# Two-layer conditioned trunk: gated MLP, retention, sparse attention and feed-forward

A Trainium2 kernel in Tile, and a series of changes to it. Each change is traced through the code, then its result is given.

The kernel runs L = 2 layers over 512 tokens of width 1024, held in the resident tile XA as four row blocks X[t]. Each layer projects into a spatially gated MLP branch, a retention branch and an attention branch with compressed, selected and window parts, then adds the output projection and a feed-forward block to X with layer norms. Most large products use operands split into high and low F32R parts, so mm3 issues three TensorE matmuls per product into the eight PSUM banks of tag "ps". VectorE and ScalarE drain the banks; with GpSimd they form softmaxes and norms, and write SBUF tiles that share slots by tag, such as "p", "big" and "t2". Tile orders dependent accesses to each tile and hands a slot on after its last access, while Python generators interleave the branches in the code.

## The inputs

The reference program's inputs, by name, type and shape:

~~~text
x: float32 [1, 512, 1024]
c: float32 [1, 1024]
w_ada: float32 [2, 1024, 6144]
b_ada: float32 [2, 6144]
w_in: float32 [2, 1024, 2840]
a_ln_g: float32 [2, 4, 64]
a_ln_b: float32 [2, 4, 64]
a_ws: float32 [2, 4, 128, 128]
a_bs: float32 [2, 4, 128]
b_gn_g: float32 [2, 4, 64]
b_gn_b: float32 [2, 4, 64]
c_pos_k: float32 [2, 32, 64]
c_w1_k: float32 [2, 2048, 64]
c_w2_k: float32 [2, 64, 64]
c_pos_v: float32 [2, 32, 64]
c_w1_v: float32 [2, 2048, 64]
c_w2_v: float32 [2, 64, 64]
w_out: float32 [2, 1024, 1024]
ln1_g: float32 [2, 1024]
ln1_b: float32 [2, 1024]
w_up: float32 [2, 1024, 5632]
conv_w: float32 [2, 3, 5632]
conv_b: float32 [2, 5632]
w_down: float32 [2, 2816, 1024]
ln2_g: float32 [2, 1024]
ln2_b: float32 [2, 1024]
~~~

## The kernel

This version passes the check below. Parts that the changes do not touch are left out, as marked.

~~~python
import math
from contextlib import ExitStack
import numpy as np
import concourse.bass as bass
import concourse.tile as tile
from concourse import mybir
from concourse._compat import with_exitstack
F32 = mybir.dt.float32
F32R = mybir.dt.float32r
BF16 = mybir.dt.bfloat16
AF = mybir.ActivationFunctionType
OP = mybir.AluOpType
AX = mybir.AxisListType
P = 128
S = 512
D = 1024
NT = S // P
KD = D // P
L = 2
HD = 64
IN_COLS = 2840
DFF = 2816
NFF = DFF // P
EPS = 1e-5
ALPHA = (2 * L) ** 0.25
NEG = -1e30
NCMP = 31
PB = 5
C_ZA, C_QB, C_KB, C_VB, C_GB = 0, 512, 768, 1024, 1280
C_QC, C_KCM, C_VCM, C_KSL, C_VSL, C_KWN, C_VWN = 1536, 2048, 2176, 2304, 2432, 2560, 2688
_TABS = [("ident", P), ("cs", NT * 64), ("zx", 8), ("cdec", 2),
         ("m01", 32), ("gmask", P), ("vm", 2), ("cmask", P), ("mcmp", S)]
TAB = {}
# ... lines 34 to 37 left out
NTAB = _o
UNDO = [float(np.exp(-P * np.log1p(-np.exp2(-5.0 - h)))) for h in range(4)]
KTAB = TAB["cmask"][0]
def _tables():
    t = np.zeros((P, NTAB), np.float32)
    def put(name, a):
        a0, a1 = TAB[name]
        t[:, a0:a1] = np.asarray(a, np.float32).reshape(P, a1 - a0)
# ... lines 46 to 70 left out
class Weights:
    AHEAD = 2
    on_pool = ("rq", "rk", "rv", "rg", "wo")
    def __init__(self, nc, pool, jobs):
        self.nc, self.pool, self.jobs = nc, pool, jobs
        self.i = 0
        self.raw = {}
        self.parts = {}
        self.slots = {}
    def load(self, i):
        if i >= len(self.jobs) or i in self.raw or i in self.parts:
            return
        t = self.pool.tile([P, 1024], F32, tag="wraw", name="wraw", bufs=3)
        for view, src in self.jobs[i][2]:
            self.nc.sync.dma_start(view(t), src)
        self.raw[i] = t
    def split(self, i):
# ... lines 88 to 97 left out
        else:
            hi = self.pool.tile([P, 1024], F32R, tag="whi", name="whi", bufs=3)
            lo = self.pool.tile([P, 1024], F32R, tag="wlo", name="wlo", bufs=3)
# ... lines 101 to 126 left out
def tile_trunk(ctx, tc, I, tab, out, dbg=None, layers=L):
    nc = tc.nc
    V, A, G, T = nc.vector, nc.scalar, nc.gpsimd, nc.tensor
    const = ctx.enter_context(tc.tile_pool(name="const", bufs=1))
    wpool = ctx.enter_context(tc.tile_pool(name="w", bufs=2))
    pool = ctx.enter_context(tc.tile_pool(name="sb", bufs=1))
    psum = ctx.enter_context(tc.tile_pool(name="ps", bufs=8, space=bass.MemoryType.PSUM))
    def ps():
        return psum.tile([P, 512], F32, tag="ps", name="ps")
    def t2(dt=F32):
        return pool.tile([P, 512], dt, tag="t2", name="t2", bufs=4)
    def m4(name):
        return pool.tile([P, 1024], F32, tag="m4", name=name, bufs=5)
    def big(name, dt=F32):
        return pool.tile([P, 13 * P], dt, tag="big", name=name, bufs=4)
    def pt(dt=F32):
        return pool.tile([P, 512], dt, tag="p", name="pt", bufs=PB)
    def hA(name, dt=F32R):
        return pool.tile([P, 4, 512], dt, tag="hA", name=name, bufs=4)
    def hB(name, dt=F32R):
        return pool.tile([P, 4, 512], dt, tag="hB", name=name, bufs=4)
    def h4(name, dt=F32R):
        return pool.tile([P, 2, 512], dt, tag="h4", name=name, bufs=1)
    def load(dst, src):
        tc.keep_in_program_order(nc.sync.dma_start(dst, src))
    def show(name, ap):
        if dbg is not None and name in dbg:
            nc.sync.dma_start(dbg[name], ap)
    def mark(name):
        if dbg is not None and "_mark" in dbg:
            dbg["_mark"](nc, name)
    def sub(o, a, hi):
        V.tensor_tensor(o, a, hi.bitcast(F32), op=OP.subtract)
    jobs = []
    def in_src(l, c0, w):
        return I["w_in"][l].rearrange("(k p) n -> p k n", p=P)[:, :, c0:c0 + w]
    def job_cols(key, l, parts, k0=0, k1=KD):
        tot = sum(w for _, w in parts)
        kk = k1 - k0
        srcs = []
        off = 0
        for c0, w in parts:
            srcs.append((lambda t, off=off, w=w, tot=tot, kk=kk:
                         t[:, :kk * tot].rearrange("p (k n) -> p k n", k=kk)[:, :, off:off + w],
                         in_src(l, c0, w)[:, k0:k1, :]))
            off += w
        jobs.append((key, kk * tot, srcs))
    ADA_RUNS = {0: (0, D), 1: (3 * D, 4 * D), 2: (2 * D, 5 * D)}
    WO_EARLY = 1
    WO_ORDER = ([(cc, h) for h in range(2) for cc in range(WO_EARLY)] +
                [(cc, h) for cc in range(WO_EARLY, 4) for h in range(2)])
    ADA_AT = [n for n in range(4, 60) if n % 8 != 7]
    def ada_jobs(l, bank):
        wa = I["w_ada"][l].rearrange("(p k) n -> p k n", k=KD)
        return [(("ada", l, bank, k, h), "raw", [(lambda t: t[:, :D], wa[:, k, c0:c0 + D])])
                for k in range(KD) for h, c0 in enumerate(ADA_RUNS[bank])] + [None, None]
    def job_tm(key, l, parts):
        for h in range(2):
            job_cols(key + (h,), l, parts, 4 * h, 4 * h + 4)
    def job_rows(key, ap, r0, ncol, c0, nr):
        srcs = [(lambda t: t[:, :nr * ncol].rearrange("p (k n) -> p k n", k=nr),
                 ap[r0:r0 + nr * P, c0:c0 + ncol].rearrange("(k p) n -> p k n", p=P))]
        jobs.append((key, nr * ncol, srcs))
    VGK = ((0, 3), (3, 6), (6, 8))
# ... lines 191 to 226 left out
    cin = const.tile([P, KD], F32, name="cin")
    nc.sync.dma_start(cin, I["c"].rearrange("b (p k) -> p (b k)", k=KD))
    ce = const.tile([P, KD], F32, name="ce")
# ... lines 230 to 233 left out
    tb = const.tile([P, KTAB], F32, name="tb")
    def tabv(name):
        a, b = TAB[name]
        return tb[:, a:b]
# ... lines 238 to 240 left out
    identb = const.tile([P, P], BF16, name="identb")
    cmaskb = const.tile([P, P], BF16, name="cmaskb")
    mcmpb = const.tile([P, S], BF16, name="mcmpb")
    mhalf = const.tile([P, 16], F32, name="mhalf")
    def tables():
        load(tb[:, P:], tab[:, P:KTAB])
        tm_, tm2 = t2()[:, :P], t2()
        load(tm_, tab[:, KTAB:KTAB + P])
        load(tm2, tab[:, KTAB + P:])
        G.tensor_copy(identb, ident)
        G.tensor_copy(cmaskb, tm_)
        G.tensor_copy(mcmpb, tm2)
        G.memset(mhalf, -0.5)
    ones = const.tile([P, 32], F32, name="ones")
    V.memset(ones, 1.0)
    ones_row = const.tile([1, P], F32, name="ones_row")
    V.memset(ones_row, 1.0)
    XA = const.tile([P, NT, D], F32, name="xa")
    X = [XA[:, t, :] for t in range(NT)]
    def bcast_row(dst, src):
        load(dst, src[None, :].to_broadcast([P, src.shape[0]]))
# ... lines 262 to 273 left out
    def ada_dve(l, bank):
        accs = []
        bt = ada_bias(l, bank)
        for c0 in ADA_RUNS[bank]:
            acc = m4("acc")
            accs.append(acc)
            for k in range(KD):
# ... lines 281 to 284 left out
                else:
                    V.scalar_tensor_tensor(acc, raw, ce[:, k:k + 1], acc, op0=OP.mult, op1=OP.add)
                yield
        pm = ps()
        for a in range(4):
            T.matmul(pm[32 * a:32 * a + 32, :], ones, accs[a // 2][:, (a % 2) * 512:(a % 2 + 1) * 512],
                     start=True, stop=True, tile_position=(0, 32 * a))
        yield
        yield from ada_finish(l, bank, pm, bt)
    def ada_bias(l, bank):
        bt = pool.tile([P, 512], F32, tag="adab", name="adab", bufs=1)
        for a in range(4):
            c0 = ADA_RUNS[bank][a // 2] + 512 * (a % 2)
            nc.gpsimd.dma_start(bt[32 * a:32 * a + 32, :], I["b_ada"][l][None, c0:c0 + 512].to_broadcast([32, 512]))
        return bt
    def ada_finish(l, bank, pm, bt):
        ms = pool.tile([P, 512], F32, tag="modg", name="modg", bufs=1) if bank == 2 else bt
        V.tensor_tensor(ms, pm, bt, op=OP.add)
        res = ms
        yield
        if bank != 2:
            pc = ps()
            for j in range(4):
                T.transpose(pc[:, j * P:(j + 1) * P], ms[:, j * P:(j + 1) * P], ident)
            res = pool.tile([P, 2, KD], F32, tag="modc", name="modc", bufs=3)
            V.tensor_copy(res.rearrange("p s (a j) -> p (s a) j", j=4),
                          pc.rearrange("p (j s x) -> p s j x", j=4, s=4)[:, :, :, 0])
            V.tensor_scalar(res[:, 1, :], res[:, 1, :], 1.0, None, op0=OP.add)
        ada_out[l, bank] = res
        yield
    ada_out = {}
    IN_HALVES = 4
    START_AT = 2
    SCALE_POOL = 0
    R_ENG = V
    FILL_RATE = 1.0
    N_ENG, N_ENG2 = V, V
    LAST = 4
    TC, TD, TE = 512, D, 512
    def ada_ahead(l):
        for bank in range(3):
            yield from ada_dve(l, bank)
    def run(g):
        for _ in g:
            pass
    def params(l):
        rows = t2()[:68, :P]
        for j, nm in enumerate(("ln1_g", "ln1_b", "ln2_g", "ln2_b")):
            nc.sync.dma_start(rows[8 * j:8 * j + 8, :], I[nm][l].rearrange("(k p) -> k p", p=P))
        for j, nm in enumerate(("c_pos_k", "c_pos_v")):
            nc.sync.dma_start(rows[32 + 16 * j:48 + 16 * j, :],
                              I[nm][l].rearrange("(m a) d -> m (a d)", a=2))
        nc.sync.dma_start(rows[64:68, :], I["a_bs"][l])
        cw = t2()[:44, :].rearrange("k (w p) -> k w p", w=4)
        nc.sync.dma_start(cw[:, 0:3, :], I["conv_w"][l].rearrange("w (k p) -> k w p", p=P))
        nc.sync.dma_start(cw[:, 3, :], I["conv_b"][l].rearrange("(k p) -> k p", p=P))
        pp = ps()
        T.transpose(pp[:, 0:68], rows, ident[:68, :68])
        for j in range(4):
            T.transpose(pp[:, 68 + 44 * j:112 + 44 * j], cw[:, j, :], ident[:44, :44])
        cols = pool.tile([P, 244], F32, tag="pcol", name="pcol", bufs=1)
        V.tensor_copy(cols, pp[:, :244])
        return dict(ln1g=cols[:, 0:8], ln1b=cols[:, 8:16], ln2g=cols[:, 16:24], ln2b=cols[:, 24:32],
                    pos=[cols[:, 32:48], cols[:, 48:64]], bs=cols[:, 64:68],
                    cw=cols[:, 68:244].rearrange("p (w k) -> p w k", w=4))
    def affine(mc, g=None, b=None):
        ab = pool.tile([P, 2, KD], F32, tag="ab", name="ab", bufs=1)
        if g is None:
            V.tensor_copy(ab[:, 0, :], mc[:, 1, :])
            V.tensor_copy(ab[:, 1, :], mc[:, 0, :])
        else:
            V.tensor_tensor(ab[:, 0, :], mc[:, 1, :], g, op=OP.mult)
            V.tensor_tensor(ab[:, 1, :], mc[:, 1, :], b, op=OP.mult)
            V.tensor_tensor(ab[:, 1, :], ab[:, 1, :], mc[:, 0, :], op=OP.add)
        return ab
    def to_h(t, src, ab, hh, hl):
        for q in range(2):
# ... lines 362 to 366 left out
            for j in range(4):
# ... lines 368 to 371 left out
                else:
                    V.tensor_scalar(o, i, ab[:, 0, c:c + 1], ab[:, 1, c:c + 1], op0=OP.mult, op1=OP.add)
            hi = hh[q].rearrange("p j n -> p (j n)")[:, t * 512:(t + 1) * 512]
            A.copy(hi, h32)
            sub(hl[q].rearrange("p j n -> p (j n)")[:, t * 512:(t + 1) * 512], h32, hi)
    def mm3(o, lh, ll, rh, rl, first, last):
        T.matmul(o, lh, rh, start=first, stop=False)
        T.matmul(o, lh, rl, start=False, stop=False)
        T.matmul(o, ll, rh, start=False, stop=last)
    def hpart(h, k):
        return h[k // 4][:, k % 4, :]
    def htok(h, k, t0, t1):
        j = k % 4
        v = h[k // 4].rearrange("p j n -> p (j n)").rearrange("p (t j n) -> p t j n", t=NT, n=P)
        return v[:, t0, j, :] if t1 == t0 + 1 else v[:, t0:t1, j, :]
    def norm64(x, gt, bt_, eng):
        xg = x.rearrange("p (n d) -> p n d", d=HD)
        ng = 8
        st = pool.tile([P, 4, ng], F32, tag="nst", name="nst", bufs=2)
        V.reduce_sum(st[:, 0, :], xg, axis=AX.X)
        V.tensor_scalar(st[:, 1, :], st[:, 0, :], -1.0 / HD, None, op0=OP.mult)
        V.tensor_tensor(xg, xg, st[:, 1, :, None].to_broadcast([P, ng, HD]), op=OP.add)
        sq = t2()
        A.activation(sq, x, AF.Square)
        V.reduce_sum(st[:, 2, :], sq.rearrange("p (n d) -> p n d", d=HD), axis=AX.X)
        V.tensor_scalar(st[:, 2, :], st[:, 2, :], 1.0 / HD, EPS, op0=OP.mult, op1=OP.add)
        G.tensor_tensor(st[:, 3, :], st[:, 2, :], mhalf[:, :ng], op=OP.pow)
        V.tensor_tensor(xg, xg, st[:, 3, :, None].to_broadcast([P, ng, HD]), op=OP.mult)
        xn = x.rearrange("p (n f) -> p n f", f=256)
        eng.tensor_tensor(xn, xn, gt[:, None, :].to_broadcast([P, 2, 256]), op=OP.mult)
        eng.tensor_tensor(xn, xn, bt_[:, None, :].to_broadcast([P, 2, 256]), op=OP.add)
    def compress_load(l):
        w1 = []
        for nm in ("c_w1_k", "c_w1_v"):
            w = big("w1")[:, :1024].rearrange("p (m e) -> p m e", m=16)
            load(w, I[nm][l].rearrange("(m p) e -> p m e", p=P))
            w1.append(w)
        w2 = pool.tile([P, 2, 256], F32, tag="al", name="cw2", bufs=1)[:64, :, :P]
        load(w2[:, 0, 0:64], I["c_w2_k"][l])
        load(w2[:, 0, 64:128], I["c_w2_k"][l])
        load(w2[:, 1, 0:64], I["c_w2_v"][l])
        return w1, w2
    def compress_in(pk, pos):
        F = big("F")[:, :1024].rearrange("p (h g n m) -> p h g n m", h=2, g=2, n=32)
        for h in range(2):
            for g in range(2):
                for a in range(2):
                    src = pk[64 * g:64 * g + 64, :].rearrange("p (n m a) -> p a n m", n=32, a=2)[:, a]
                    V.tensor_tensor(F[64 * a:64 * a + 64, h, g], src,
                                    pos[64 * a:64 * a + 64, None, 8 * h:8 * h + 8].to_broadcast([64, 32, 8]),
                                    op=OP.add)
        return F
    def compress_mm(F, w1):
        pc = ps()
        for m in range(16):
            h = m // 8
            T.matmul(pc[:64, :62], w1[:, m, :], F[:, h, :, h:h + 31, m % 8], start=(m == 0), stop=(m == 15))
        return pc
    for l in range(layers):
        mark(f"{l}ada")
        if l == 0:
            hh = [hA("hh0"), hA("hh1")]
            hl = [hA("hl0"), hA("hl1")]
        else:
            hh, hl = nxt_h
        def hx(h, k, t0, t1):
            return htok(h, k, t0, t1) if l else hpart(h, k)[:, t0 * P:t1 * P]
        def fm(key, o, part=None, wt=None):
            wt = wt or ws.next(key)
            n0, n1 = (0, 512) if part is None else (256 * part, 256 * part + 256)
            for k in range(KD):
                c = slice(k * P, (k + 1) * P)
                oo = o[:, n0:n1].rearrange("p (t n) -> p t n", n=P) if l else o[:, n0:n1]
                mm3(oo, wt[0][:, c], wt[1][:, c], hx(hh, k, n0 // P, n1 // P), hx(hl, k, n0 // P, n1 // P),
                    k == 0 and n0 == 0, k == KD - 1 and n1 == 512)
            return wt
        def tm(wt, o, t, n, k0, k1, first, last):
            wh, wl = [w[:, :(k1 - k0) * n].rearrange("p (k n) -> p k n", n=n) for w in wt]
            for k in range(k0, k1):
                a, b = hx(hh, k, t, t + 1), hx(hl, k, t, t + 1)
                T.matmul(o, a, wh[:, k - k0, :], start=(first and k == 0), stop=False)
                T.matmul(o, a, wl[:, k - k0, :], start=False, stop=False)
                T.matmul(o, b, wh[:, k - k0, :], start=False, stop=(last and k == KD - 1))
        def tm_all(key, done):
            wts = []
            for tp in range(2):
                bank = ps()
                for h in range(2):
                    if not tp:
                        wts.append(ws.next(key + (h,)))
                    for s_ in range(2):
                        tm(wts[h], bank[:, s_ * 256:(s_ + 1) * 256], 2 * tp + s_, 256, 4 * h, 4 * h + 4,
                           s_ == 0, s_ == 1)
                        if h and s_:
                            done(tp, bank)
                        yield
        mark(f"{l}in")
        Q = [hB("q0"), hB("q1")] if l else None
        def put_q(r, pq):
            qa, qb = Q[0][:, r, :], Q[1][:, r, :]
            A.activation(qa[0:64], pq[0:64], AF.Copy, scale=HD ** -0.5)
            A.activation(qb[64:128], pq[64:128], AF.Copy, scale=HD ** -0.5)
            V.scalar_tensor_tensor(qa[64:128], pq[0:64], HD ** -0.5, qa[0:64].bitcast(F32),
                                   op0=OP.mult, op1=OP.subtract)
            V.scalar_tensor_tensor(qb[0:64], pq[64:128], HD ** -0.5, qb[64:128].bitcast(F32),
                                   op0=OP.mult, op1=OP.subtract)
# ... lines 478 to 500 left out
        else:
            ab = pool.tile([P, 2, KD], F32, tag="ab", name="ab", bufs=1)
# ... lines 503 to 506 left out
            def load_x(k):
                if k < KD:
                    c = slice(k * P, (k + 1) * P)
                    load(XA[:, :, c], xv[:, :, c])
            def load_a(k):
                if k < KD:
                    r = hB("a0", F32).rearrange("p a n -> p (a n)").rearrange("p (k s n) -> p k s n", k=KD, s=2)
                    for k0, k1 in ((0, 4), (4, 8)) if k == 0 else ((0, 8),):
                        for s_ in (1, 0):
                            load(r[:, k0:k1, s_, :], wa[:, k0:k1, s_ * D + k * P:s_ * D + (k + 1) * P])
                    raws[k] = r
            def start_acc(k):
                r = raws.pop(k)
                acc = pt()[:, :256].rearrange("p (s n) -> p s n", s=2)
                for k2 in range(KD):
                    if k2 == 0:
                        V.tensor_scalar(acc, r[:, 0], ce[:, 0:1], None, op0=OP.mult)
                    else:
                        V.scalar_tensor_tensor(acc, r[:, k2], ce[:, k2:k2 + 1], acc, op0=OP.mult, op1=OP.add)
                return acc
# ... lines 527 to 540 left out
            def start_x(k):
                xT[k] = ps()
                for t in range(NT):
                    T.transpose(xT[k][:, t * P:(t + 1) * P], XA[:, t, k * P:(k + 1) * P], ident)
# ... lines 545 to 580 left out
            Q = [hB("q0"), hB("q1")]
            for r in range(4):
                put_q(r, banks[r])
        PC, CS = [], []
        def cmp_scores(kc):
            for g in range(2):
                pc = ps()
                for r in range(4):
                    T.matmul(pc[32 * r:32 * r + 32, :], kc[:, g * 32:(g + 1) * 32], Q[g][:, r, :].bitcast(F32),
                             start=True, stop=True, tile_position=(0, 32 * r))
                CS.append(pool.tile([P, 512], F32, tag="yc", name="cs", bufs=2))
                V.tensor_tensor(CS[g], pc, mcmpb, op=OP.add)
        def cmp_softmax(tp):
            pc = ps()
            for ii in range(2):
                i = 2 * tp + ii
                for g in range(2):
                    T.transpose(pc[:, (2 * ii + g) * P:(2 * ii + g + 1) * P], CS[g][:, i * P:(i + 1) * P], ident)
            p = pt()
            p3 = p.rearrange("p (h n) -> p h n", n=32)
            s3 = pc.rearrange("p (h n) -> p h n", n=32)
            sm = pool.tile([P, 3, 16], F32, tag="csm", name="csm", bufs=2)
            V.reduce_max(sm[:, 0, :], s3, axis=AX.X, negate=True)
            V.tensor_tensor(p3, s3, sm[:, 0, :, None].to_broadcast([P, 16, 32]), op=OP.add)
            A.activation(p, p, AF.Exp)
            V.reduce_sum(sm[:, 1, :], p3, axis=AX.X)
            V.reciprocal(sm[:, 1, :], sm[:, 1, :])
            V.tensor_tensor(sm[:, 2, :].rearrange("p (i h) -> p i h", i=2),
                            sm[:, 1, :].rearrange("p (i h) -> p i h", i=2),
                            gates[:, 2 * tp:2 * tp + 2, :].rearrange("p i (h b) -> p i h b", b=3)[:, :, :, 0],
                            op=OP.mult)
            V.tensor_tensor(p3, p3, sm[:, 2, :, None].to_broadcast([P, 16, 32]), op=OP.mult)
            if tp == 0:
                V.tensor_tensor(p3[:, :8], p3[:, :8], tabv("m01")[:, None, :].to_broadcast([P, 8, 32]), op=OP.mult)
            return p
        def cmp_transpose(tp, p):
            if not PC:
                PC.extend(pool.tile([P, 512], F32, tag="pcT", name="pcT", bufs=2) for _ in range(2))
            pT = ps()
            for ii in range(2):
                for g in range(2):
                    T.transpose(pT[:, (2 * g + ii) * P:(2 * g + ii + 1) * P],
                                p[:, (2 * ii + g) * P:(2 * ii + g + 1) * P], ident)
            for g in range(2):
                A.copy(PC[g][:, tp * 256:(tp + 1) * 256], pT[:, g * 256:(g + 1) * 256])
        U, Vv = m4("U"), m4("Vv")
        for j, (nm, dst) in enumerate((("za0", U), ("za1", Vv))):
            run(tm_all((nm, l), lambda tp, pz, dst=dst: A.activation(
                dst[:, tp * 512:(tp + 1) * 512], pz, AF.Gelu_apprx_tanh)))
            if j == 0:
                hid = t2()[:64, :256].rearrange("p (g r n) -> p g r n", g=2, r=4)
                hk = pool.tile([64, 2, 32], F32, tag="hk", name="hk", bufs=1)
                G.memset(hid, 0.0)
                G.memset(hk, 0.0)
                pc = compress_mm(cmp_ps[0], w1[0])
                A.activation(hk[:, :, 0:31], pc[:64, :62].rearrange("p (g n) -> p g n", g=2), AF.Gelu_apprx_tanh)
                pc = compress_mm(cmp_ps[1], w1[1])
                for g in range(2):
                    A.activation(hid[:, g, :, 0:31],
                                 pc[:64, None, g * 31:(g + 1) * 31].to_broadcast([64, 4, 31]), AF.Gelu_apprx_tanh)
                pc = ps()
                T.matmul(pc[:, 0:64], w2[:, 0, :], hk.rearrange("p g n -> p (g n)"), start=True, stop=True)
                for g in range(2):
                    T.matmul(pc[:, 64 + 64 * g:128 + 64 * g], hid[:, g].rearrange("p r n -> p (r n)"),
                             w2[:, 1, 0:64], start=True, stop=True)
                kc = pool.tile([P, 64], F32, tag="kc", name="kc", bufs=1)
                A.copy(kc, pc[:, 0:64])
                vcs = pool.tile([P, 2, 2, HD], F32, tag="vcs", name="vcs", bufs=1)
                for g in range(2):
                    for s in range(2):
                        V.tensor_scalar(vcs[:, g, s, :], pc[:, 64 + 64 * g:128 + 64 * g],
                                        tabv("vm")[:, s:s + 1], None, op0=OP.mult)
                cmp_scores(kc)
        show(f"u{l}", U)
        VS = h4("vs", F32).rearrange("p b (t n) -> p b t n", t=NT)
        gates = pool.tile([P, NT, 24], F32, tag="gates", name="gates", bufs=1)
        pv = [ps() for _ in range(NT)]
        for k0, k1 in VGK:
            wt = ws.next(("vg", l, k0))
            for t in range(NT):
                tm(wt, pv[t][:, :280], t, 280, k0, k1, True, True)
        for t in range(NT):
            A.copy(VS[:, :, t, :], pv[t][:, :256].rearrange("p (b n) -> p b n", b=2))
            A.activation(gates[:, t, :], pv[t][:, 256:280], AF.Exp, scale=-1.0)
        gf = gates.rearrange("p t n -> p (t n)")
        V.tensor_scalar(gf, gf, 1.0, None, op0=OP.add)
        V.reciprocal(gf, gf)
        def gmlp():
            al = pool.tile([P, 2, 256], F32, tag="al", name="al", bufs=1)
            bcast_row(al[:, 0, :], I["a_ln_g"][l].rearrange("g d -> (g d)"))
            bcast_row(al[:, 1, :], I["a_ln_b"][l].rearrange("g d -> (g d)"))
            aw = t2()
            nc.sync.dma_start(aw.rearrange("p (g s) -> p g s", g=4), I["a_ws"][l].rearrange("g t s -> t g s"))
            for hf in range(2):
                norm64(Vv[:, hf * 512:(hf + 1) * 512], al[:, 0, :], al[:, 1, :], N_ENG)
                yield
            pw = ps()
            for g in range(4):
                T.transpose(pw[:, g * P:(g + 1) * P], aw[:, g * P:(g + 1) * P], ident)
            wT = t2()
            V.tensor_tensor(wT.rearrange("p (g t) -> p g t", g=4), pw.rearrange("p (g t) -> p g t", g=4),
                            tabv("gmask")[:, None, :].to_broadcast([P, 4, P]), op=OP.mult)
            yield
            uv = U.rearrange("p (c g d) -> p g c d", c=NT, g=4)
# ... lines 685 to 692 left out
        KH = hB("kh")
        KL = hB("kl")
# ... lines 695 to 712 left out
        RB = {}
        def retention():
            bl = pool.tile([P, 2, 256], F32, tag="al", name="bl", bufs=1)
            bcast_row(bl[:, 0, :], I["b_gn_g"][l].rearrange("g d -> (g d)"))
            bcast_row(bl[:, 1, :], I["b_gn_b"][l].rearrange("g d -> (g d)"))
            R = [m4("rot").rearrange("p (c n) -> p c n", c=NT) for _ in range(2)]
# ... lines 719 to 735 left out
            for j, nm in enumerate(("rq", "rk")):
                def put(tp, pz, j=j):
                    for s in range(2):
                        rotate(pz[:, s * 256:(s + 1) * 256], R[j][:, 2 * tp + s, :], 2 * tp + s,
                               zx[:, 4 * j:4 * j + 4])
# ... lines 741 to 743 left out
            def put_g(tp, pz):
                d = gb[:, tp * 512:(tp + 1) * 512]
                A.activation(d, pz, AF.Exp, scale=-1.0)
                V.tensor_scalar(d, d, 1.0, None, op0=OP.add)
                V.reciprocal(d, d)
                V.tensor_tensor(d, d, pz, op=OP.mult)
# ... lines 750 to 752 left out
            st = pool.tile([P, 4, HD], F32, tag="state", name="state", bufs=1)
            G.memset(st, 0.0)
            cdec = tabv("cdec")
            for c in range(NT):
# ... lines 757 to 792 left out
                if c < NT - 1:
                    for h in range(4):
# ... lines 795 to 798 left out
                        else:
                            V.scalar_tensor_tensor(st[rs, h, :], st[rs, h, :], cdec[rs, h // 2:h // 2 + 1],
                                                   src, op0=OP.mult, op1=OP.add)
                yield
            show(f"ob{l}", o)
            for hf in range(2):
                hs = slice(hf * 512, (hf + 1) * 512)
                norm64(o[:, hs], bl[:, 0, :], bl[:, 1, :], N_ENG2)
                N_ENG2.tensor_tensor(gb[:, hs], gb[:, hs], o[:, hs], op=OP.mult)
                yield
            RB["yb"] = gb
        YC = {}
        def scores(hp, b, i):
            g = hp // 2
            n = P * (i + 1)
            if i <= 1:
                bank = ps()
                o = [bank[:, e * 256:e * 256 + n] for e in range(2)]
            else:
                o = [ps()[:, :n] for e in range(2)]
            for e in range(2):
                qs = Q[g][:, 2 * (hp % 2) + e, i * P:(i + 1) * P]
                T.matmul(o[e], qs, KH[:, 2 * b + g, :n], start=True, stop=False)
                T.matmul(o[e], qs, KL[:, 2 * b + g, :n], start=False, stop=False)
                T.matmul(o[e][:, i * P:n], identb, cmaskb, start=False, stop=True)
            sm = pool.tile([P, 4, 2], F32, tag="sm", name="sm", bufs=4)
            if i <= 1:
                V.reduce_max(sm[:, 0, :], bank.rearrange("p (e n) -> p e n", e=2)[:, :, :n], axis=AX.X, negate=True)
            else:
                for e in range(2):
                    V.reduce_max(sm[:, 0, e:e + 1], o[e], axis=AX.X, negate=True)
            pp = [pt(), pt()]
            for e in range(2):
                A.activation(pp[e][:, :n], o[e], AF.Exp, bias=sm[:, 0, e:e + 1], accum_out=sm[:, 1, e:e + 1])
            V.reciprocal(sm[:, 2, :], sm[:, 1, :])
            for e in range(2):
                c = 3 * (2 * hp + e) + 1 + b
                if e < SCALE_POOL:
                    G.scalar_tensor_tensor(pp[e][:, :n], pp[e][:, :n], sm[:, 2, e:e + 1],
                                           gates[:, i, c:c + 1].to_broadcast([P, n]), op0=OP.mult, op1=OP.mult)
                else:
                    V.tensor_scalar(pp[e][:, :n], pp[e][:, :n], sm[:, 2, e:e + 1], gates[:, i, c:c + 1],
                                    op0=OP.mult, op1=OP.mult)
            return pp
        def scores0(hp):
            g = hp // 2
            bank = ps()
            for e in range(2):
                o = bank[:, e * 256:(e + 1) * 256].rearrange("p (b n) -> p b n", b=2)
                qs = Q[g][:, 2 * (hp % 2) + e, :P]
                T.matmul(o, qs, KH[:, g::2, :P], start=True, stop=False)
                T.matmul(o, qs, KL[:, g::2, :P], start=False, stop=False)
                T.matmul(o, identb, cmaskb[:, None, :].to_broadcast([P, 2, P]), start=False, stop=True)
            sm = pool.tile([P, 4, 2], F32, tag="sm", name="sm", bufs=4).rearrange("p (a c) b -> p a (c b)", a=2)
            b4 = bank.rearrange("p (j n) -> p j n", j=4)
            V.reduce_max(sm[:, 0, :], b4, axis=AX.X, negate=True)
            pp = pt().rearrange("p (j n) -> p j n", j=4)
            for j in range(4):
                A.activation(pp[:, j, :], b4[:, j, :], AF.Exp, bias=sm[:, 0, j:j + 1], accum_out=sm[:, 1, j:j + 1])
            V.reciprocal(sm[:, 1, :], sm[:, 1, :])
            for j in range(4):
                c = 3 * (2 * hp + j // 2) + 1 + j % 2
                V.tensor_scalar(pp[:, j, :], pp[:, j, :], sm[:, 1, j:j + 1], gates[:, 0, c:c + 1],
                                op0=OP.mult, op1=OP.mult)
            return [[pp[:, 2 * e + b, :] for e in range(2)] for b in range(2)]
        def transposes(i, pp, PT):
            for e in range(2):
                pb = ps()
                for j in range(i + 1):
                    T.transpose(pb[:, j * P:(j + 1) * P], pp[e][:, j * P:(j + 1) * P], ident)
                A.copy(PT[e][:, i:i + 3 * i + 1:3, :], pb[:, :(i + 1) * P].rearrange("p (j q) -> p j q", q=P))
        def pv_mm(hp, b, PT, po):
            g = hp // 2
            for j in range(NT):
                for e in range(2):
                    T.matmul(po[64 * e:64 * e + 64, j * P:], VS[:, b, j, 64 * g:64 * g + 64],
                             PT[e][:, 4 * j:4 * j + NT - j, :].rearrange("p a q -> p (a q)"),
                             start=(b == 0 and j == 0), stop=False, tile_position=(0, 64 * e))
            if b == 0:
                return
            rs = slice(64 * (hp % 2), 64 * (hp % 2) + 64)
            for e in range(2):
                T.matmul(po[64 * e:64 * e + 64, :], vcs[rs, g, e, :], PC[g][rs], start=False, stop=True,
                         tile_position=(64 * (hp % 2), 64 * e))
            YC[hp] = pool.tile([P, 512], F32, tag="yc", name="yc", bufs=2)
            A.copy(YC[hp], po)
        def attention():
            units = [(hp, b, i) for hp in range(4) for b in range(2) for i in range(NT)]
            LOOK = 2
            pend = {}
            PT = po = None
            for u, (hp, b, i) in enumerate(units):
                for v in range(u, min(u + LOOK + 1, len(units))):
                    if v not in pend:
                        h_, b_, i_ = units[v]
                        if i_ == 0 and not b_:
                            pend[v], pend[v + NT] = scores0(h_)
                        else:
                            pend[v] = scores(*units[v])
                if i == 0:
                    PT = [big("pT").rearrange("p (a q) -> p a q", q=P) for _ in range(2)]
                    if b == 0:
                        po = ps()
                yield
                transposes(i, pend[u], PT)
                pend[u] = None
                yield
                if i == NT - 1:
# ... lines 907 to 932 left out
        def pair_slots(*tags):
            tg = iter(tags)
            shape = {"big": ([P, 13 * P], 4), "m4": ([P, 1024], 5)}
            def one():
                t = next(tg)
                return pool.tile(shape[t][0], F32R, tag=t, name="wx", bufs=shape[t][1])[:, :1024]
            return lambda: (one(), one())
# ... lines 940 to 942 left out
        wo = {}
        def wo_mm(cc, t, po, k0=0, k1=8, first=True, last=True):
            sl = slice(t * P, (t + 1) * P)
            for k in range(k0, k1):
                wh, wl = wo[cc, k // 4]
                mm3(po, hpart(yh, k)[:, sl], hpart(yl, k)[:, sl], wh[:, k % 4, :], wl[:, k % 4, :],
                    first and k == 0, last and k == 7)
        def wo_get(cc, hf, ahead=Weights.AHEAD):
            wo[cc, hf] = [w.rearrange("p (k n) -> p k n", k=4) for w in ws.next(("wo", l, cc, hf), ahead)]
        yh = yl = None
        def put_y(c, src):
            q, j = divmod(c, 4)
            A.copy(yh[q][:, j, :], src)
            sub(yl[q][:, j, :], src, yh[q][:, j, :])
# ... lines 957 to 985 left out
        def rows(l, goff, gname, bname, scale):
# ... lines 987 to 996 left out
            return gr, lg_, lb_
        def gains(t, lgr, lbr):
            tc.keep_in_program_order(G.tensor_tensor(X[t], X[t], lgr, op=OP.mult))
            G.tensor_tensor(X[t], X[t], lbr, op=OP.add)
        def resid(t, c0, n, o, gr, eng):
            tmp = t2()[:, :n]
            V.tensor_tensor(tmp, o, gr[:, c0:c0 + n], op=OP.mult)
            eng.tensor_tensor(X[t][:, c0:c0 + n], X[t][:, c0:c0 + n], tmp, op=OP.add)
        def stats(t, st, nst):
            mv = pool.tile([P, 4], F32, tag="mv", name="mv", bufs=4)
            V.bn_aggr(mv[:, 0:2], st[:, :nst, :])
            G.tensor_scalar(mv[:, 2:3], mv[:, 1:2], EPS, None, op0=OP.add)
            G.tensor_tensor(mv[:, 3:4], mv[:, 2:3], mhalf[:, 0:1], op=OP.pow)
            return mv
        def normalize(t, mv):
            V.tensor_scalar(X[t], X[t], mv[:, 0:1], mv[:, 3:4], op0=OP.subtract, op1=OP.mult)
        mark(f"{l}wout")
# ... lines 1014 to 1017 left out
        bst = [pool.tile([P, 4, 6], F32, tag="bst", name="bst", bufs=4) for _ in range(NT)]
# ... lines 1019 to 1055 left out
        GT = [hA(f"g{q}", F32) for q in range(4)]
        def gsl(ct):
            if ct < 16:
                return GT[ct // 4][:, ct % 4, :]
            return GX[(ct - 16) // 3][:, (ct - 16) % 3, :]
        GX = []
# ... lines 1062 to 1109 left out
        bst = [pool.tile([P, 4, 6], F32, tag="bst", name="bst", bufs=4) for _ in range(NT)]
        for ct in range(NFF - LAST, NFF):
            def slot():
                t = hB("wx").rearrange("p (h a) n -> p h (a n)", h=2)
                return t[:, 0, :], t[:, 1, :]
            ws.slots["dn", l, ct] = slot
        gtail = []
        def gsplit(ct):
            if ct <= NFF - LAST:
                gh, gl = pt(F32R), pt(F32R)
            else:
                if not gtail:
                    gtail.extend(big("gt", F32R)[:, :1536].rearrange("p (a n) -> p a n", a=3) for _ in range(2))
                gh, gl = [g[:, ct - (NFF - LAST) - 1, :] for g in gtail]
            A.copy(gh, gsl(ct))
            sub(gl, gsl(ct), gh)
            return gh, gl
        gs = {0: gsplit(0)}
        def down(t, half, ct, gp, wt, a=0, b=512):
            sl = slice(t * P, (t + 1) * P)
            wh, wl = [w[:, half * 512 + a:half * 512 + b] for w in wt]
            mm3(pd[t][half][:, a:b], gp[0][:, sl], gp[1][:, sl], wh, wl, ct == 0, ct == NFF - 1)
# ... lines 1132 to 1140 left out
        for ct in range(NFF - LAST, NFF):
            wts[ct] = ws.next(("dn", l, ct))
            if ct + 1 < NFF:
                gs[ct + 1] = gsplit(ct + 1)
        def finish(t, mv):
            to_h(t, X[t], ab, *nxt_h)
        def norm_act(t, mv, c0, c1):
            nb = pool.tile([P, 2], F32, tag="nb", name="nb", bufs=2)
            G.tensor_tensor(nb[:, 0:1], mv[:, 0:1], mv[:, 3:4], op=OP.mult)
            G.tensor_scalar(nb[:, 1:2], nb[:, 0:1], -1.0, None, op0=OP.mult)
            A.activation(X[t][:, c0:c1], X[t][:, c0:c1], AF.Identity, bias=nb[:, 1:2], scale=mv[:, 3:4])
        def row_op(eng, t, row, op, c0, c1):
            tc.keep_in_program_order(eng.tensor_tensor(X[t][:, c0:c1], X[t][:, c0:c1], row[:, c0:c1], op=op))
        def put(t, c0, c1):
            nc.sync.dma_start(out[0, t * P:(t + 1) * P, c0:c1], X[t][:, c0:c1])
        for t in range(NT):
            end = l + 1 == layers and t == NT - 1
            for half in range(2):
                cuts = ((0, 512),)
# ... lines 1160 to 1162 left out
            for half in range(2):
                cuts = ((0, 512),)
                for a, b in cuts:
                    c0, c1 = half * 512 + a, half * 512 + b
                    resid(t, c0, b - a, pd[t][half][:, a:b], gr, V if t == NT - 1 else G)
                    if not end:
                        V.bn_stats(bst[t][:, half, :], X[t][:, c0:c1])
                    else:
                        for q in range(c0, c1, 256):
                            V.bn_stats(bst[t][:, q // 256, :], X[t][:, q:q + 256])
            mv = stats(t, bst[t], 4 if end else 2)
            if l + 1 < layers:
                normalize(t, mv)
                if t:
                    finish(t - 1, None)
            elif t < NT - 2:
                V.scalar_tensor_tensor(X[t], X[t], mv[:, 0:1], lgr, op0=OP.subtract, op1=OP.mult)
                V.scalar_tensor_tensor(X[t], X[t], mv[:, 3:4], lbr, op0=OP.mult, op1=OP.add)
                put(t, 0, D)
            elif t == NT - 2:
                norm_act(t, mv, 0, D)
                row_op(G, t, lgr, OP.mult, 0, TC)
            else:
                row_op(V, t - 1, lgr, OP.mult, TC, D)
                row_op(V, t - 1, lbr, OP.add, TC, D)
                put(t - 1, TC, D)
                if TD < D:
                    norm_act(t, mv, TD, D)
                row_op(G, t - 1, lbr, OP.add, 0, TC)
                put(t - 1, 0, TC)
                for c in (slice(0, TE), slice(TE, TD)) if TE else (slice(0, TD),):
                    V.scalar_tensor_tensor(X[t][:, c], X[t][:, c], mv[:, 0:1], lgr[:, c], op0=OP.subtract, op1=OP.mult)
                    V.scalar_tensor_tensor(X[t][:, c], X[t][:, c], mv[:, 3:4], lbr[:, c], op0=OP.mult, op1=OP.add)
                    put(t, c.start, c.stop)
                if TD < D:
                    row_op(G, t, lgr, OP.mult, TD, D)
                    row_op(G, t, lbr, OP.add, TD, D)
                    put(t, TD, D)
        if l + 1 < layers:
            def last_h(done=finish, gains=gains, lgr=lgr, lbr=lbr):
                done(NT - 1, None)
                for t in range(NT):
                    gains(t, lgr, lbr)
_INS = ['x', 'c', 'w_ada', 'b_ada', 'w_in', 'a_ln_g', 'a_ln_b', 'a_ws', 'a_bs', 'b_gn_g', 'b_gn_b',
        'c_pos_k', 'c_w1_k', 'c_w2_k', 'c_pos_v', 'c_w1_v', 'c_w2_v', 'w_out', 'ln1_g', 'ln1_b',
        'w_up', 'conv_w', 'conv_b', 'w_down', 'ln2_g', 'ln2_b']
_OUTS = [((1, S, D), 'float32')]
def kernel(**inputs):
# ... lines 1211 to 1214 left out
    for name in _INS:
        a = np.ascontiguousarray(inputs[name])
        arrays[f"in_{name}_dram"] = a
        ins[name] = nc.dram_tensor(f"in_{name}_dram", a.shape, mybir.dt.from_np(a.dtype), kind="ExternalInput").ap()
    tabs = _tables()
    arrays["in_tables_dram"] = tabs
    tab = nc.dram_tensor("in_tables_dram", tabs.shape, F32, kind="ExternalInput").ap()
    shape, dtype = _OUTS[0]
    out = nc.dram_tensor("out_0_dram", shape, mybir.dt.from_np(np.dtype(dtype)), kind="ExternalOutput").ap()
    with tile.TileContext(nc, schedule_with_timeline_sim=True) as tc:
        tile_trunk(tc, ins, tab, out)
    r = _run(nc, [arrays], core_ids=[0])
    return r.results[0]["out_0_dram"]
~~~

## The check

Each version is built for the chip and then run in the instruction-level simulator with its race detector on. The run must end, and the outputs must be finite and agree with the reference within bounds. A version can fail by a data race (a PSUM bank conflict among them), a semaphore race, a deadlock, NaN or inf, wrong values, a read of memory that it has not written, or a refusal by the build. The simulator fills memory that was never written with NaN and refuses most reads of bytes that still belong to an earlier tile. Tile gives a tile its slot at its first write; tiles of one tag take their slots in the order in which the code first writes them, while other ready work may be reordered; a deadlock over slots is found when the kernel is built.

## Change 1, to the kernel above

~~~diff
--- before.py
+++ after.py
@@ -890,11 +890,7 @@
             for u, (hp, b, i) in enumerate(units):
                 for v in range(u, min(u + LOOK + 1, len(units))):
                     if v not in pend:
-                        h_, b_, i_ = units[v]
-                        if i_ == 0 and not b_:
-                            pend[v], pend[v + NT] = scores0(h_)
-                        else:
-                            pend[v] = scores(*units[v])
+                        pend[v] = scores(*units[v])
                 if i == 0:
                     PT = [big("pT").rearrange("p (a q) -> p a q", q=P) for _ in range(2)]
                     if b == 0:
~~~

The change drops the scores0 path in attention, so the i == 0 units of both branches also go through scores, each with its own bank, sm and two pt tiles. Two things are to be checked: whether the PB slots of tag "p" can be freed in first-write order with LOOK units pending, and whether the two start=True groups sharing bank at i == 0 keep each other's finished sums.

Tag "p" has PB = 5 slots and scores takes two tiles per unit, so with LOOK = 2 the units u, u+1 and u+2 ask for six. The sixth, first written by the second Exp of unit u+2, takes the slot of unit u's pp[0], whose last readers are the T.transpose calls in transposes. Those calls first-write no "p" tile, so they may run ahead; they need unit u's scaled values and one bank. Unit u+2's matmuls take no "p" tile, so its one or two banks are written without that slot; while its second Exp waits, these and po are at most three of eight, and the banks of earlier units drain without it. Every wait for a "p" slot points to an earlier unit and no circle forms.

At i == 0, n is 128: e = 0 owns columns 0 to 127 of bank, e = 1 columns 256 to 383. All three matmuls of e = 0 precede the start=True of e = 1. The Trainium skill's page "PSUM — Partial Sum Buffer" states that this flag clears written bits, not data, and no later matmul adds to columns 0 to 127. V.reduce_max and the Exp read only [:n], so both sums arrive whole.

Verdict: it passes the check.

Result: the version passed the check.

## Change 2, to the kernel above

~~~diff
--- before.py
+++ after.py
@@ -406,10 +406,10 @@
             w = big("w1")[:, :1024].rearrange("p (m e) -> p m e", m=16)
             load(w, I[nm][l].rearrange("(m p) e -> p m e", p=P))
             w1.append(w)
-        w2 = pool.tile([P, 2, 256], F32, tag="al", name="cw2", bufs=1)[:64, :, :P]
-        load(w2[:, 0, 0:64], I["c_w2_k"][l])
-        load(w2[:, 0, 64:128], I["c_w2_k"][l])
-        load(w2[:, 1, 0:64], I["c_w2_v"][l])
+        w2 = pool.tile([P, 2, 256], F32, tag="al", name="cw2", bufs=1)[:, 0, :P]
+        load(w2[0:64, 0:64], I["c_w2_k"][l])
+        load(w2[0:64, 64:128], I["c_w2_k"][l])
+        load(w2[64:128, 0:64], I["c_w2_v"][l])
         return w1, w2
     def compress_in(pk, pos):
         F = big("F")[:, :1024].rearrange("p (h g n m) -> p h g n m", h=2, g=2, n=32)
@@ -425,7 +425,9 @@
         pc = ps()
         for m in range(16):
             h = m // 8
-            T.matmul(pc[:64, :62], w1[:, m, :], F[:, h, :, h:h + 31, m % 8], start=(m == 0), stop=(m == 15))
+            for j in range(2):
+                T.matmul(pc[64 * j:64 * j + 64, :62], w1[j][:, m, :], F[j][:, h, :, h:h + 31, m % 8],
+                         start=(m == 0), stop=(m == 15), tile_position=(0, 64 * j))
         return pc
     for l in range(layers):
         mark(f"{l}ada")
@@ -628,21 +630,20 @@
             run(tm_all((nm, l), lambda tp, pz, dst=dst: A.activation(
                 dst[:, tp * 512:(tp + 1) * 512], pz, AF.Gelu_apprx_tanh)))
             if j == 0:
-                hid = t2()[:64, :256].rearrange("p (g r n) -> p g r n", g=2, r=4)
+                hid = t2()[64:128, :256].rearrange("p (g r n) -> p g r n", g=2, r=4)
                 hk = pool.tile([64, 2, 32], F32, tag="hk", name="hk", bufs=1)
                 G.memset(hid, 0.0)
                 G.memset(hk, 0.0)
-                pc = compress_mm(cmp_ps[0], w1[0])
+                pc = compress_mm(cmp_ps, w1)
                 A.activation(hk[:, :, 0:31], pc[:64, :62].rearrange("p (g n) -> p g n", g=2), AF.Gelu_apprx_tanh)
-                pc = compress_mm(cmp_ps[1], w1[1])
                 for g in range(2):
                     A.activation(hid[:, g, :, 0:31],
-                                 pc[:64, None, g * 31:(g + 1) * 31].to_broadcast([64, 4, 31]), AF.Gelu_apprx_tanh)
+                                 pc[64:128, None, g * 31:(g + 1) * 31].to_broadcast([64, 4, 31]), AF.Gelu_apprx_tanh)
                 pc = ps()
-                T.matmul(pc[:, 0:64], w2[:, 0, :], hk.rearrange("p g n -> p (g n)"), start=True, stop=True)
+                T.matmul(pc[:, 0:64], w2[0:64, :], hk.rearrange("p g n -> p (g n)"), start=True, stop=True)
                 for g in range(2):
                     T.matmul(pc[:, 64 + 64 * g:128 + 64 * g], hid[:, g].rearrange("p r n -> p (r n)"),
-                             w2[:, 1, 0:64], start=True, stop=True)
+                             w2[64:128, 0:64], start=True, stop=True, tile_position=(64, 0))
                 kc = pool.tile([P, 64], F32, tag="kc", name="kc", bufs=1)
                 A.copy(kc, pc[:, 0:64])
                 vcs = pool.tile([P, 2, 2, HD], F32, tag="vcs", name="vcs", bufs=1)
~~~

The change runs both compressions in one compress_mm, side by side in partition halves of pc, and moves the value half of w2 and hid to partitions 64 to 127. Two things are to be checked: whether the two interleaved accumulation groups in compress_mm keep their partial sums, and whether the hk and hid matmuls, at different row positions, never write the second pc's bank at the same time.

compress_mm alternates j = 0 into pc[0:64, :62] and j = 1 into pc[64:128, :62] over 16 values of m. Each w1[j][:, m, :] spans 128 partitions, so both groups use row position 0 and differ in column position, 0 and 64. A start=True clears written bits only in the 32-partition quadrants its matmul writes: two for j = 0, the other two for j = 1. Both partial sums survive the interleaving.

The second pc is one bank. The hk matmul has its operands on partitions 0 to 63 and writes pc[:, 0:64] on all 128 partitions. The first hid matmul has its operands on partitions 64 to 127, tile_position=(64, 0), and writes pc[:, 64:128], again on all 128. It waits for the activation that fills hid[:, 0], which reads compress_mm's bank; it does not wait for the hk matmul to complete.

Adjacent places in the PE queue do not separate them, since different row tiles of one tiling mode overlap, and both matmuls have 64 rows and 128 columns. The Trainium skill's page "PSUM — Partial Sum Buffer" gives a collision for two row tiles of one tiling mode in one bank and quadrant at four or more fp32 columns. Here it is 64 columns in all four quadrants.

Verdict: it fails with a data race.

Result: the version failed with a data race.

~~~text
PsumBankConflict: PSUM bank conflict (core 0): PE WRITE(ps_787) and the earlier PE WRITE(ps_787) both use PSUM bank 4, partitions 0-31, and nothing orders them: the earlier instruction is PE instruction #350 and engine PE is only synchronized with PE instructions through #349. PSUM collision: two Tensor Engine matmuls from different row tiles (stationary operands at SBUF partitions 0 and 64, tiling mode 64x128) write the same PSUM bank quadrant (partitions 0-127 and 0-127) without ordering. The PE array runs different row tiles of one tiling mode concurrently; on trn2 this is NRT error 1004 (PSUM_COLLISION) at 4 or more fp32 columns per matmul and silently wrong sums at 1-2 columns. Order the two with a semaphore wait, or put them on different banks. (neuron-cc's scheduler fences such pairs, in a pass concourse does not run; Tile serializes the accesses to each PSUM bank.)
[cut]
~~~

## Change 3, to the kernel above

~~~diff
--- before.py
+++ after.py
@@ -406,10 +406,10 @@
             w = big("w1")[:, :1024].rearrange("p (m e) -> p m e", m=16)
             load(w, I[nm][l].rearrange("(m p) e -> p m e", p=P))
             w1.append(w)
-        w2 = pool.tile([P, 2, 256], F32, tag="al", name="cw2", bufs=1)[:64, :, :P]
-        load(w2[:, 0, 0:64], I["c_w2_k"][l])
-        load(w2[:, 0, 64:128], I["c_w2_k"][l])
-        load(w2[:, 1, 0:64], I["c_w2_v"][l])
+        w2 = pool.tile([P, 2, 256], F32, tag="al", name="cw2", bufs=1)[:, 0, :P]
+        load(w2[0:64, 0:64], I["c_w2_k"][l])
+        load(w2[0:64, 64:128], I["c_w2_k"][l])
+        load(w2[64:128, 0:64], I["c_w2_v"][l])
         return w1, w2
     def compress_in(pk, pos):
         F = big("F")[:, :1024].rearrange("p (h g n m) -> p h g n m", h=2, g=2, n=32)
@@ -425,7 +425,9 @@
         pc = ps()
         for m in range(16):
             h = m // 8
-            T.matmul(pc[:64, :62], w1[:, m, :], F[:, h, :, h:h + 31, m % 8], start=(m == 0), stop=(m == 15))
+            for j in range(2):
+                T.matmul(pc[64 * j:64 * j + 64, :62], w1[j][:, m, :], F[j][:, h, :, h:h + 31, m % 8],
+                         start=(m == 0), stop=(m == 15), tile_position=(0, 64 * j))
         return pc
     for l in range(layers):
         mark(f"{l}ada")
@@ -628,27 +630,26 @@
             run(tm_all((nm, l), lambda tp, pz, dst=dst: A.activation(
                 dst[:, tp * 512:(tp + 1) * 512], pz, AF.Gelu_apprx_tanh)))
             if j == 0:
-                hid = t2()[:64, :256].rearrange("p (g r n) -> p g r n", g=2, r=4)
+                hid = t2()[64:128, :256].rearrange("p (g r n) -> p g r n", g=2, r=4)
                 hk = pool.tile([64, 2, 32], F32, tag="hk", name="hk", bufs=1)
                 G.memset(hid, 0.0)
                 G.memset(hk, 0.0)
-                pc = compress_mm(cmp_ps[0], w1[0])
+                pc = compress_mm(cmp_ps, w1)
                 A.activation(hk[:, :, 0:31], pc[:64, :62].rearrange("p (g n) -> p g n", g=2), AF.Gelu_apprx_tanh)
-                pc = compress_mm(cmp_ps[1], w1[1])
                 for g in range(2):
                     A.activation(hid[:, g, :, 0:31],
-                                 pc[:64, None, g * 31:(g + 1) * 31].to_broadcast([64, 4, 31]), AF.Gelu_apprx_tanh)
-                pc = ps()
-                T.matmul(pc[:, 0:64], w2[:, 0, :], hk.rearrange("p g n -> p (g n)"), start=True, stop=True)
+                                 pc[64:128, None, g * 31:(g + 1) * 31].to_broadcast([64, 4, 31]), AF.Gelu_apprx_tanh)
+                pc, pv = ps(), ps()
+                T.matmul(pc[:, 0:64], w2[0:64, :], hk.rearrange("p g n -> p (g n)"), start=True, stop=True)
                 for g in range(2):
-                    T.matmul(pc[:, 64 + 64 * g:128 + 64 * g], hid[:, g].rearrange("p r n -> p (r n)"),
-                             w2[:, 1, 0:64], start=True, stop=True)
+                    T.matmul(pv[:, 64 * g:64 * g + 64], hid[:, g].rearrange("p r n -> p (r n)"),
+                             w2[64:128, 0:64], start=True, stop=True, tile_position=(64, 0))
                 kc = pool.tile([P, 64], F32, tag="kc", name="kc", bufs=1)
                 A.copy(kc, pc[:, 0:64])
                 vcs = pool.tile([P, 2, 2, HD], F32, tag="vcs", name="vcs", bufs=1)
                 for g in range(2):
                     for s in range(2):
-                        V.tensor_scalar(vcs[:, g, s, :], pc[:, 64 + 64 * g:128 + 64 * g],
+                        V.tensor_scalar(vcs[:, g, s, :], pv[:, 64 * g:64 * g + 64],
                                         tabv("vm")[:, s:s + 1], None, op0=OP.mult)
                 cmp_scores(kc)
         show(f"u{l}", U)
~~~

The change computes both compressions in partition halves of one bank, moves value operands to partitions 64 to 127, and gives the hid matmuls their own bank pv. Two things are to be checked: whether the two start=True groups interleaved in compress_mm's pc leave each other's sums intact, and whether the hk matmul and the row-64 hid matmuls write separate banks that the ps ring can supply.

In compress_mm the j = 0 matmuls write pc[0:64, :62] and the j = 1 matmuls pc[64:128, :62], 16 each, interleaved. Both stationary operands cover 128 partitions, so there is a single row position; the column positions are 0 and 64, matching the output partitions. The Trainium skill's page "PSUM — Partial Sum Buffer" limits what start=True clears to the bank's quadrants that the matmul writes. Those are partitions 0 to 63 for one group and 64 to 127 for the other, so neither loses its bits. The Gelu reads then take matching halves: hk from pc[:64], hid from pc[64:128].

The hk matmul, on operand partitions 0 to 63, writes pc[:, 0:64]. The two hid matmuls, on partitions 64 to 127, write pv[:, 0:64] and pv[:, 64:128]. pc and pv are separate ps() tiles of [P, 512] F32, one 2 KiB bank each, so the two row positions never meet in a bank. With compress_mm's bank this block holds three of eight slots. Gelu drains the first, A.copy(kc, ...) the second and V.tensor_scalar the third, and each reads only columns written for it.

Verdict: it passes the check.

Result: the version passed the check.

## Change 4, on top of change 3

~~~diff
--- before.py
+++ after.py
@@ -649,7 +649,7 @@
                 vcs = pool.tile([P, 2, 2, HD], F32, tag="vcs", name="vcs", bufs=1)
                 for g in range(2):
                     for s in range(2):
-                        V.tensor_scalar(vcs[:, g, s, :], pv[:, 64 * g:64 * g + 64],
+                        V.tensor_scalar(vcs[:, g, s, :], pc[:, 64 + 64 * g:128 + 64 * g],
                                         tabv("vm")[:, s:s + 1], None, op0=OP.mult)
                 cmp_scores(kc)
         show(f"u{l}", U)
~~~

The change makes the vcs products read columns 64 to 191 of pc instead of the columns of pv, while the hid matmuls still write pv. Two things are to be checked: whether pc's columns 64 to 191 hold this layer's hid products when V.tensor_scalar reads them, and whether pv's slot returns to the ps ring when its matmuls are its only accesses.

`pc, pv = ps(), ps()` makes two tiles in two banks. The only write to this pc is the hk matmul, into pc[:, 0:64]. The two hid matmuls write pv[:, 64 * g:64 * g + 64], which is columns 0 to 127 of the other bank. V.tensor_scalar now reads pc[:, 64 + 64 * g:128 + 64 * g]: columns 64 to 127 for g = 0 and 128 to 191 for g = 1. No matmul of this tile covers any of those 128 columns. A start=True clears written bits over the bank but leaves the bytes of unwritten columns as they were, so they still belong to the tile that held this slot of the ps ring earlier. The first vcs product reads them.

pv keeps two accesses, the hid matmuls, and no reader. Its release follows its accessors, so its slot comes back once both have completed; the ring of eight loses nothing and no wait is left open.

The fault is therefore the read of pc. On a chip it would also be harmful: vcs would be built from a former tile's contents and passed on to pv_mm, while the value products in pv go unused.

Verdict: it reads memory that it has not written, or goes out of bounds.

Result: the version read memory that it had not written, or went out of bounds.

~~~text
RuntimeError: Attempt to read data for psum tensor ps_787 (id: 27) accessed memory that's potentially conflicting with
  - ps_566 (line 135, id: 23)
~~~
